# A change to a kernel

A Trainium2 kernel in raw Bass. Each change is traced through the code before it is run; then its result is given, and at the end why.

## The inputs

From the reference program:

~~~python
D_MODEL = 1024
BATCH = 1
SEQ = 2048
DEPTH = 1
CHUNK = 64
N_MIXERS = 3
PLE_DIM = 256
D_FF = 4 * D_MODEL
NORM_EPS = 1e-6
SSM_GROUP = 16
SSM_GROUPS = D_MODEL // SSM_GROUP
SSM_STATE = 64
DT_MIN = 1e-3
DT_MAX = 1e-1
CONV_WIDTH = 3
FOX_HEAD_DIM = 64
FOX_HEADS = D_MODEL // FOX_HEAD_DIM
Q_BLOCK = 128
N_SSM_LAYERS = len(range(0, DEPTH, N_MIXERS))
N_CONV_LAYERS = len(range(1, DEPTH, N_MIXERS))
N_FOX_LAYERS = len(range(2, DEPTH, N_MIXERS))
D_MIX = D_MODEL
EPS = 1e-6
NEG = -1e30
ATT_HEAD_DIM = 64
D_ATT = D_MIX // 4
ATT_HEADS = D_ATT // ATT_HEAD_DIM
ATT_LEFT_CHUNKS = 8
ATT_BAND = (ATT_LEFT_CHUNKS + 1) * CHUNK
MAX_REL = 128
N_REL = 2 * MAX_REL + 1
D_ML = D_MIX // 2
ML_HEADS = 4
ML_HEAD_DIM = D_ML // ML_HEADS
ML_CONV = 4
D_CONV = D_MIX - D_ATT - D_ML
CONV_WIDTH_2 = 31
IN_SIZES = (D_ATT, D_ATT, D_ATT, D_ATT,
            D_ML, D_ML, D_ML, D_ML, D_ML,
            ML_HEADS, ML_HEADS,
            D_CONV, D_CONV, D_CONV)
def setup_inputs(seed=0):
    out = dict(first_inputs(seed))
    for name, value in second_inputs(seed + 1).items():
        if name != "x":
            out[name + "_2"] = value
    return out
def setup_inputs(seed=0):
    import zlib
    import numpy as np
    out = dict(_drawn_inputs(seed))
    spreads = {}
    factors = {'norm_ple': 2.747, 'ssm_lam_re': 8.0, 'ml_b_i_2': 5.173}
    for name, (base, spread) in spreads.items():
        noise = np.random.default_rng([zlib.crc32(name.encode()), seed]).standard_normal(out[name].shape)
        drawn = base * np.exp(spread * noise) if base else spread * noise
        out[name] = __import__('jax').numpy.asarray(drawn.astype(out[name].dtype))
    for name, factor in factors.items():
        out[name] = (out[name] * factor).astype(out[name].dtype)
    return out
~~~

## The kernel

This version passes the check below. Parts that the changes do not touch are left out, as marked.

~~~python
from contextlib import ExitStack
import concourse.bass as bass
from concourse import mybir
ALU = mybir.AluOpType
ACT = mybir.ActivationFunctionType
AX = mybir.AxisListType
F32 = mybir.dt.float32
F32R = mybir.dt.float32r
P = 128
SEQ = 2048
D = 1024
EPS = 1e-6
# ... lines 13 to 31 left out
T = 16
# ... lines 33 to 40 left out
def s5_setup(nc, env, d, ctx):
# ... lines 42 to 50 left out
    rms = sb("s5_rms", [P, T])
# ... lines 52 to 82 left out
    with nc.Block() as block:
# ... lines 84 to 116 left out
        def _(act):
# ... lines 118 to 130 left out
            act.activation(rms[:], ss[:], ACT.Sqrt, scale=1.0 / D, bias=eps[:]).then_inc(rms_sqrt, 1)
# ... lines 132 to 137 left out
        def _(dve):
# ... lines 139 to 209 left out
            then(dve.reciprocal(ss[:], rms[:]))
# ... lines 211 to 537 left out
before = lambda j, by_act: sum(b == by_act for b in BY_ACT[:j])
# ... lines 539 to 1159 left out
def attention(nc, env, d, ctx):
# ... lines 1161 to 1192 left out
    def schedule(engine, stages, extra=None):
        def step(b, par, h, inside):
            for off, stage in stages:
                db, hh = (h + off) // A_HEADS, (h + off) % A_HEADS
                if inside:
                    stage(b + db, (par + db) % 2, hh, KT)
                elif 0 <= b + db < N_QB:
                    stage(b + db, (par + db) % 2, hh, min(b + db + 1, KT))
        for u in range(-2, 6 * A_HEADS):
            step(u // A_HEADS, u // A_HEADS % 2, u % A_HEADS, False)
            if extra:
                extra(u)
        with engine.Fori(3, N_QB // 2 - 1) as b2:
            for par in range(2):
                for h in range(A_HEADS):
                    step(2 * b2 + par, par, h, True)
        for u in range((N_QB - 2) * A_HEADS, N_QB * A_HEADS + 2):
            step(u // A_HEADS, u // A_HEADS % 2, u % A_HEADS, False)
    def need(engine, semaphore, value):
        if not isinstance(value, int) or value > 0:
            engine.wait_ge(semaphore, value)
    with nc.Block() as block:
# ... lines 1215 to 1253 left out
        def _(act):
# ... lines 1255 to 1284 left out
            schedule(act, [(1, weigh), (0, copy)], lambda u: rows.weights(act) if u == ROWS_AT + GateRows.N_SCANS else None)
        @block.vector
        def _(dve):
# ... lines 1288 to 1306 left out
            def scores(b, s, h, nb):
# ... lines 1308 to 1323 left out
            def output(b, s, h, nb):
# ... lines 1325 to 1340 left out
            schedule(dve, [(2, scores), (0, invert), (-1, output), (-2, gate)], extra)
        @block.tensor
        def _(pe):
# ... lines 1344 to 1351 left out
            def scores(b, s, h, nb):
# ... lines 1353 to 1377 left out
            def turn_output(b, s, h, nb):
# ... lines 1379 to 1383 left out
            schedule(pe, [(2, scores), (0, turn), (-1, values), (-2, turn_output)])
# ... lines 1385 to 1390 left out
class GateRows:
# ... lines 1392 to 1419 left out
    def weights(self, act):
# ... lines 1421 to 1469 left out
def mlstm_chunks(nc, env, d, ctx):
# ... lines 1471 to 1479 left out
    sc = sb("m_sc", [P, 2, 4 * H])
# ... lines 1481 to 1504 left out
    names = ("qp sc am dm s kt sd kw num upd c ad den rec h hm sq rn r h2 h3 x om").split()
    S = {n: sem(f"m_{n}_done") for n in names}
    (qp_done, sc_done, am_done, dm_done, s_done, kt_done, sd_done, kw_done, num_done, upd_done, c_done,
     ad_done, den_done, rec_done, h_done, hm_done, sq_done, rn_done, r_done, h2_done, h3_done, x_done, om_done) = S.values()
    ready, va_set, mask_set = sem("m_ready"), sem("m_va_set"), sem("m_mask_set")
    def schedule(engine, stages):
        def step(c, par, inside):
            for off, stage in stages:
                if inside or 0 <= c + off < N_MC:
                    stage(c + off, (par + off) % 2)
        for c in range(-2, 4):
            step(c, c % 2, False)
        with engine.Fori(2, N_MC // 2 - 1) as i:
            for par in range(2):
                step(2 * i + par, par, True)
        for c in range(N_MC - 2, N_MC + 4):
            step(c, c % 2, False)
    with nc.Block() as block:
        @block.sync
        def _(sp):
            for s in range(2):
                sp.sem_inc(st[s], 16)
            sp.dma_start(gain[:], d["ml_gain"]).then_inc(ld_g, 16)
            sp.wait_ge(rows.st, 32)
            def tokens(c):
                return bass.ds(c * MC if isinstance(c, int) else sp.snap(c * MC, min_val=0, max_val=SEQ - MC), MC)
            def load_values(c, s):
                src = d["tm"][tokens(c), 256:256 + M_W].rearrange("p (h n) -> p h n", h=H)
                sp.wait_ge(num_done, c + 1)
                sp.sem_inc(ready, 1)
                sp.wait_ge(upd_done, c + 1)
                sp.sem_inc(ready, 1)
                sp.dma_start(va[:, s, :, 0:P], src).then_inc(va_ld[s], 16)
            def load_keys(c, s):
                src_k, src_q = (d["fm"][M_QK.start + i * H:M_QK.start + (i + 1) * H, :, tokens(c)].rearrange("k p n -> p k n") for i in (1, 0))
                sp.wait_ge(kt_done, c + 1)
                sp.sem_inc(ready, 1)
                sp.dma_start(ks[:, s], src_k).then_inc(kq_ld[s], 16)
                sp.wait_ge(qp_done, c + 1)
                sp.sem_inc(ready, 1)
                sp.dma_start(qr[:, s], src_q).then_inc(kq_ld[s], 16)
            def load_gates(c, s):
                src = d["tm"][tokens(c), 256 + M_W:256 + 3 * M_W]
                sp.wait_ge(h3_done, c + 1)
                sp.sem_inc(ready, 1)
                sp.dma_start(oz[:, s], src).then_inc(oz_ld[s], 16)
            def load_rows(c, s):
                rows = d["rows"][:, :, tokens(c)].partition_broadcast(P)
                sp.wait_ge(am_done, c + 1)
                sp.sem_inc(ready, 1)
                sp.wait_ge(qp_done, c + 1)
                sp.sem_inc(ready, 1)
                sp.dma_start(bc[:, s], rows).then_inc(bc_ld[s], 16)
            def store(c, s):
                dst = d["mixed"][2:2 + H, :, tokens(c)].rearrange("k p n -> p k n")
                sp.wait_ge(om_done, c + 1)
                sp.dma_start(dst, om[:, s]).then_inc(st[s], 16)
            def step(c, par, inside):
                for off, transfer in ((2, load_values), (3, load_keys), (0, load_gates), (4, load_rows), (-3, store)):
                    if inside or 0 <= c + off < N_MC:
                        transfer(c + off, (par + off) % 2)
            for c in range(-4, 4):
                step(c, c % 2, False)
            with sp.Fori(2, N_MC // 2 - 2) as i:
                for par in range(2):
                    step(2 * i + par, par, True)
            for c in range(N_MC - 4, N_MC + 3):
                step(c, c % 2, False)
            for s in range(2):
                sp.wait_ge(st[s], 16 + 16 * (N_MC // 2))
        @block.gpsimd
        def _(pool):
            pool.memset(mask[:], 0.0).then_inc(mask_set, 1)
            pool.wait_ge(mask_set, 1)
            pool.affine_select(out=mask[:], in_=mask[:], compare_op=ALU.is_ge, fill=NEG, base=0,
                               pattern=[[1, MC]], channel_multiplier=-1).then_inc(mask_set, 1)
            pool.sem_inc(qp_done, 2)
            pool.sem_inc(hm_done, 2)
            pool.sem_inc(h3_done, 2)
            pool.wait_ge(tok_done, 3)
# ... lines 1585 to 1590 stand in the diff
                pool.wait_ge(bc_ld[s], 8 * c + (16 - 8 * s))
                pool.wait_ge(kq_ld[s], 16 * c + (32 - 16 * s))
                pool.wait_ge(num_done, c + 1)
                pool.tensor_tensor(qp[:, s], qr[:, s], bc[:, s, 1], ALU.mult).then_inc(qp_done, 1)
            def gate_o(c, s):
                pool.wait_ge(h_done, c + 2)
                pool.wait_ge(h2_done, c + 1)
                pool.wait_ge(oz_ld[s], 8 * c + (16 - 8 * s))
                pool.tensor_tensor(hm[:, s], hb[:, s], oz[:, s, 0:M_W].rearrange("p (h n) -> p h n", h=H),
                                   ALU.mult).then_inc(hm_done, 1)
            def gate_z(c, s):
                pool.wait_ge(h2_done, c + 3)
                pool.tensor_tensor(hz[:, s], hz[:, s], oz[:, s, M_W:].rearrange("p (h n) -> p h n", h=H),
                                   ALU.mult).then_inc(h3_done, 1)
            schedule(pool, [(1, scalars), (1, queries), (-1, gate_o), (-2, gate_z)])
        @block.scalar
        def _(act):
            act.preload_act_table_set("natural_log_exp_and_others")
            act.sem_inc(dm_done, 2)
            act.sem_inc(kw_done, 2)
            def weights(c, s):
                act.wait_ge(am_done, c + 3)
                act.wait_ge(sc_done, 2 * c + 2)
                act.wait_ge(sd_done, c + 1)
                for h in range(H):
                    step = act.activation(dm[:, s, h], am[:, s, h], ACT.Exp, bias=sc[:, s, h:h + 1])
                step.then_inc(dm_done, 1)
            def weighted_keys(c, s):
                act.wait_ge(kt_done, c + 3)
                act.wait_ge(upd_done, c + 1)
                for h in range(H):
                    step = act.activation(kw[:, s, h], kt_ps[:, h], ACT.Copy, scale=sc[:, s, 2 * H + h:2 * H + h + 1])
                step.then_inc(kw_done, 1)
            def denominators(c, s):
                act.wait_ge(num_done, c + 3)
                act.wait_ge(den_done, c + 1)
                act.activation(two(ad[:, s, :, None]), heads(n_ps)[:, :, :, P:CW], ACT.Abs).then_inc(ad_done, 1)
            def rms(c, s):
                act.wait_ge(hm_done, c + 3)
                for h in range(H):
                    step = act.activation(junk[:, h], hm[:, s, h], ACT.Square, accum_out=ssq[:, s, h:h + 1])
                step.then_inc(sq_done, 1)
                act.wait_ge(sq_done, c + 1)
# ... lines 1634 to 1640 stand in the diff
                dve.sem_inc(S[n], 2)
            dve.memset(va[:, :, :, P:CW], 1.0).then_inc(va_set, 1)
            dve.memset(state[:], 0.0).then_inc(c_done, 1)
            dve.sem_inc(h_done, 1)
            def exponents(c, s):
                dve.wait_ge(bc_ld[s], 8 * c + (16 - 8 * s))
                dve.wait_ge(dm_done, c + 1)
                dve.tensor_tensor(am[:, s], bc[:, s, 0], mask[:, None, :].to_broadcast([P, H, MC]), ALU.add).then_inc(am_done, 1)
            def scores(c, s):
                dve.wait_ge(s_done, c + 1)
                dve.wait_ge(dm_done, c + 3)
                dve.wait_ge(num_done, c + 1)
                dve.scalar_tensor_tensor(sd[:, s], s_ps[s][:], M_SCALE, dm[:, s], ALU.mult, ALU.mult).then_inc(sd_done, 1)
            def quotient(c, s):
                dve.wait_ge(ad_done, c + 1)
                dve.tensor_tensor(dn[:, s], ad[:, s], sc[:, s, H:2 * H], ALU.max).then_inc(den_done, 1)
                dve.wait_ge(den_done, c + 3)
                dve.reciprocal(rc[:, s], dn[:, s]).then_inc(rec_done, 1)
                dve.wait_ge(rec_done, c + 1)
                dve.wait_ge(hm_done, c + 1)
                dve.tensor_tensor(two(hb[:, s]), heads(n_ps)[:, :, :, 0:P],
                                  two(rc[:, s, :, None]).to_broadcast([P, 2, 2, P]), ALU.mult).then_inc(h_done, 1)
            def new_state(c, s):
                dve.wait_ge(upd_done, c + 3)
                dve.wait_ge(sc_done, 2 * c + 2)
                dve.wait_ge(c_done, c + 1)
                for h in range(H):
                    step = dve.scalar_tensor_tensor(state[:, h], state[:, h], sc[:, s, 3 * H + h:3 * H + h + 1], head(u_ps, h),
                                                    ALU.mult, ALU.add)
                step.then_inc(c_done, 1)
            def normalise(c, s):
                dve.wait_ge(r_done, c + 1)
                dve.wait_ge(x_done, c + 1)
                dve.tensor_tensor(hz[:, s], hm[:, s], rr[:, s, :, None].to_broadcast([P, H, P]), ALU.mult).then_inc(h2_done, 1)
            def output(c, s):
                dve.wait_ge(x_done, c + 3)
                dve.wait_ge(st[s], 8 * c + (16 - 8 * s))
                dve.tensor_tensor(om[:, s], x_ps[:], gain[:, :, None].to_broadcast([P, H, MC]), ALU.mult).then_inc(om_done, 1)
            dve.wait_ge(ld_g, 16)
            dve.wait_ge(mask_set, 2)
            dve.wait_ge(turned, 2)
            t = x_ps[:].rearrange("p a b -> p (a b)")[:, 0:3 * H * N_MC].rearrange("p (c n) -> p c n", n=3 * H)
# ... lines 1683 to 1689 stand in the diff
                pe.sem_inc(S[n], 2)
            pe.wait_ge(va_set, 1)
            pe.wait_ge(rows.spread, 1)
            pe.wait_ge(rows.a_done, 7)
            pe.wait_ge(rows.set, 3)
            tok_ps = x_ps[:].rearrange("p a b -> p (a b)")
            for c in range(N_MC):
                for i, r in enumerate((rows.A, rows.C, rows.E)):
                    at = (3 * c + i) * H
                    last = pe.transpose(tok_ps[:, at:at + H], r[:, c * MC:(c + 1) * MC], ident[0:H, 0:H])
            last.then_inc(turned, 1)
            pe.matmul(kt_ps[:].rearrange("p a b -> p (a b)")[:, 0:H * N_MC], rows.one[:], rows.dd[:].rearrange("p h c -> p (h c)"),
                      start=True, stop=True).then_inc(turned, 1)
            pe.wait_ge(tok_done, 3)
            def key_products(c, s):
                pe.wait_ge(kq_ld[s], 16 * c + (32 - 16 * s))
                pe.wait_ge(sd_done, c + 1)
                for h in range(H):
                    last = pe.matmul(s_ps[s][:, h], ks[:, s, h], qr[:, s, h], start=True, stop=True)
                last.then_inc(s_done, 1)
                pe.wait_ge(kw_done, c + 2)
                for h in range(H):
                    last = pe.transpose(kt_ps[:, h], ks[:, s, h], ident[:])
                last.then_inc(kt_done, 1)
            def numerators(c, s):
                pe.wait_ge(va_ld[s], 8 * c + (16 - 8 * s))
                pe.wait_ge(sd_done, c + 3)
                pe.wait_ge(qp_done, c + 3)
                pe.wait_ge(c_done, c + 1)
                pe.wait_ge(h_done, c + 1)
                for h in range(H):
                    pe.matmul(head(n_ps, h), sd[:, s, h], va[:, s, h], start=True, stop=False)
                    last = pe.matmul(head(n_ps, h), qp[:, s, h], state[:, h], start=False, stop=True)
                last.then_inc(num_done, 1)
                pe.wait_ge(kw_done, c + 3)
                for h in range(H):
                    last = pe.matmul(head(u_ps, h), kw[:, s, h], va[:, s, h], start=True, stop=True)
                last.then_inc(upd_done, 1)
            def turn_output(c, s):
                pe.wait_ge(h3_done, c + 3)
                pe.wait_ge(om_done, c) if not isinstance(c, int) or c > 0 else None
# ... lines 1731 to 1737 stand in the diff
OT = P
N_OT = SEQ // OT
def finish(nc, env, d, ctx):
    sb, ps, sem = tools(nc, ctx)
    ident, eps = env["ident"], env["eps"]
    z = sb("cv_z", [P, C_TILES, SEQ])
    acc = sb("cv_acc", [P, C_TILES, SEQ])
    par = sb("cv_par", [P, 2, C_TILES])
    ones = sb("cv_ones", [P, P])
    sq = sb("cv_sq", [P, 2, C_TILES, CN])
    ln, rr = sb("cv_ln", [P, 2, CN]), sb("cv_rr", [P, 2, CN])
    wr = sb("o_wr", [P, 2, D])
    wh, wl = sb("o_wh", [P, KD, D], F32R), sb("o_wl", [P, KD, D], F32R)
    m = sb("o_m", [P, 2, KD, OT])
    mh, ml = sb("o_mh", [P, 2, KD, OT], F32R), sb("o_ml", [P, 2, KD, OT], F32R)
    x = sb("o_x", [P, 2, KD, OT])
    y = sb("o_y", [P, 2, D])
    y_ps = [ps(f"o_y_ps{i}", [P, 2, D // 2]) for i in range(2)]
    x_ps = [ps(f"o_x_ps{i}", [P, 2, D // 2]) for i in range(2)]
    m_ps, v_ps = x_ps
    ld_a, ld_z, ld_p, ones_set, mean, xc_done, sq_done, var, ln_done, r_done, y_norm, s_done, out_done, st_c = (
        sem(f"cv_{n}") for n in ("ld_a ld_z ld_p ones_set mean xc_done sq_done var ln_done r_done y_norm s_done "
                                 "out_done st").split())
    ld_w, ld_m, ld_x, st = ([sem(f"o_{n}{s}") for s in range(2)] for n in ("ld_w", "ld_m", "ld_x", "st"))
    wh_done, wl_done, mh_done, ml_done, y_done, add_done, turned, ready, xs_copied = (
        sem(f"o_{n}") for n in ("wh_done", "wl_done", "mh_done", "ml_done", "y_done", "add_done", "turned", "ready", "xs_copied"))
    with nc.Block() as block:
        @block.sync
        def _(sp):
            for s in range(2):
                sp.sem_inc(st[s], 16)
            sp.dma_start(acc[:], d["cva"].rearrange("k p n -> p k n")).then_inc(ld_a, 16)
            sp.dma_start(par[:], d["cv_par"]).then_inc(ld_p, 16)
            sp.wait_ge(ld_a, 16)
            w = d["w_out"].rearrange("(k p) n -> k p n", p=P)
            for k in range(KD):
                if k >= 2:
                    sp.wait_ge(wl_done, k - 1)
                sp.dma_start(wr[:, k % 2], w[k]).then_inc(ld_w[k % 2], 16)
                if k == 1:
                    sp.dma_start(z[:], d["fm"][C_Z].rearrange("k p n -> p k n")).then_inc(ld_z, 16)
            sp.wait_ge(out_done, C_TILES)
            sp.dma_start(d["mixed"][6:6 + C_TILES].rearrange("k p n -> p k n"), acc[:]).then_inc(st_c, 16)
            sp.wait_ge(st_c, 16)
            def load(c, s):
                at = bass.ds(c * OT if isinstance(c, int) else sp.snap(c * OT, min_val=0, max_val=SEQ - OT), OT)
                src_m, src_x = (d[n][:, :, at].rearrange("k p n -> p k n") for n in ("mixed", "x2"))
                sp.wait_ge(ml_done, c + 1)
                sp.sem_inc(ready, 1)
                sp.dma_start(m[:, s], src_m).then_inc(ld_m[s], 16)
                sp.wait_ge(turned, c + 1)
                sp.sem_inc(ready, 1)
                sp.dma_start(x[:, s], src_x).then_inc(ld_x[s], 16)
            def store(c, s):
                dst = d["out"][bass.ds(c * OT if isinstance(c, int) else sp.snap(c * OT, min_val=0, max_val=SEQ - OT), OT)]
                sp.wait_ge(add_done, c + 1 + 2)
                sp.sem_inc(ready, 1)
                sp.dma_start(dst, y[:, s]).then_inc(st[s], 16)
            for c in range(2):
                load(c, c)
            with sp.Fori(0, N_OT // 2 - 1) as i:
                for s in range(2):
                    load(2 * i + (2 + s), s)
                    store(2 * i + s, s)
            for s in range(2):
                store(N_OT - 2 + s, s)
            for s in range(2):
                sp.wait_ge(st[s], 16 + 16 * (N_OT // 2))
        @block.scalar
        def _(act):
            def square(i):
                act.wait_ge(xc_done, C_TILES * (i + 1))
                if i >= 2:
                    act.wait_ge(var, i - 1)
                act.activation(sq[:, i % 2], acc[:, :, i * CN:(i + 1) * CN], ACT.Square).then_inc(sq_done, 1)
            def weights(k):
                act.wait_ge(ld_w[k % 2], 16 * (k // 2) + 16)
                act.copy(wh[:, k], wr[:, k % 2]).then_inc(wh_done, 1)
            act.preload_act_table_set("natural_log_exp_and_others")
            for i in range(-1, N_CN):
                if i + 1 < N_CN:
                    square(i + 1)
                if i >= 0:
# ... lines 1821 to 1826 left out
                    weights(i)
# ... lines 1828 to 1831 left out
            for k in range(N_CN, KD):
                weights(k)
# ... lines 1834 to 2030 left out
~~~

## The check

Each version is built for the chip and then run in the instruction-level simulator with its race detector on. The run must end, and the outputs must be finite and agree with the reference within bounds. A version can fail by a data race, a semaphore race, a deadlock, NaN or inf, wrong values, a read of memory that it has not written, or a refusal by the build. The simulator fills memory that was never written with NaN and refuses most reads of bytes that still belong to an earlier tile.

## Change 1, to the kernel above

~~~diff
--- before.py
+++ after.py
@@ -1585,6 +1585,8 @@
             def scalars(c, s):
                 pool.wait_ge(kw_done, c + 1)
                 pool.wait_ge(den_done, c + 1)
+                if not (isinstance(c, int) and c == 0):
+                    pool.wait_ge(c_done, c)
                 pool.tensor_copy(sc[:, s, 0:3 * H], tok[:, bass.ds(c, 1)].rearrange("p o n -> p (o n)")).then_inc(sc_done, 1)
                 pool.tensor_copy(sc[:, s, 3 * H:], dec[:, :, bass.ds(c, 1)].rearrange("p h o -> p (h o)")).then_inc(sc_done, 1)
             def queries(c, s):
@@ -1634,7 +1636,7 @@
                 act.activation(ln[:, s], ssq[:, s], ACT.Ln, bias=eps[:], scale=1.0 / P).then_inc(rn_done, 1)
                 act.wait_ge(rn_done, c + 1)
                 act.activation(rr[:, s], ln[:, s], ACT.Exp, scale=-0.5).then_inc(r_done, 1)
-            schedule(act, [(1, weights), (0, denominators), (1, weighted_keys), (-1, rms)])
+            schedule(act, [(1, weights), (1, weighted_keys), (0, denominators), (-1, rms)])
         @block.vector
         def _(dve):
             for n in ("am", "sd", "den", "h2"):
@@ -1683,7 +1685,7 @@
             dve.tensor_copy(tok[:, :, 0:2 * H], t[:, :, 0:2 * H]).then_inc(tok_done, 1)
             dve.tensor_scalar(tok[:, :, 2 * H:], t[:, :, 2 * H:], M_SCALE, None, ALU.mult).then_inc(tok_done, 1)
             dve.tensor_copy(dec[:], kt_ps[:].rearrange("p a b -> p (a b)")[:, 0:H * N_MC].rearrange("p (h c) -> p h c", h=H)).then_inc(tok_done, 1)
-            schedule(dve, [(-2, normalise), (2, exponents), (0, new_state), (0, quotient), (1, scores), (-4, output)])
+            schedule(dve, [(-2, normalise), (2, exponents), (1, scores), (0, quotient), (0, new_state), (-4, output)])
         @block.tensor
         def _(pe):
             for n in ("kt", "num", "upd", "x"):
@@ -1731,7 +1733,7 @@
                 for h in range(H):
                     last = pe.transpose(x_ps[:, h], hz[:, s, h], ident[:])
                 last.then_inc(x_done, 1)
-            schedule(pe, [(0, numerators), (1, key_products), (-3, turn_output)])
+            schedule(pe, [(1, key_products), (0, numerators), (-3, turn_output)])
 C_TILES = 2
 CN = 512
 N_CN = SEQ // CN
~~~

### Trace

1. The diff, in order.
 - Pool `scalars(c)` gains `wait_ge(c_done, c)` except at integer 0, before the two writes of `sc[:, s]`.
 - ACT swaps `denominators(c)` (n_ps to ad) with `weighted_keys(c+1)` (kt_ps to kw).
 - DVE turns `new_state(c), quotient(c), scores(c+1)` into `scores(c+1), quotient(c), new_state(c)` (state, u_ps, sc, n_ps, s_ps, sd).
 - PE puts `key_products(c+1)` (s_ps, kt_ps) ahead of `numerators(c)` (n_ps, u_ps).

2. Counts. kt, num, upd, x, qp, hm, h3, dm, kw, am, sd, den and h2 start at 2, so stage c leaves c+3. c_done and h_done start at 1 and stage c leaves c+2. s, ad, rec, r and om start at 0. sc_done gains 2 per chunk.

3. Is the added wait right? `scalars(c)` overwrites the slot of c-2. `c_done >= c` means `new_state(c-2)`, the last reader of `sc[..., 3H+h]`. c=1 asks for 1, given by the state memset; c=2 asks for 2, given by `new_state(0)`; c=9 asks for 9, given by `new_state(7)`. den_done no longer implies new_state, and this line replaces that. The other readers are covered by `kw_done >= c+1` (ACT, strict FIFO, weights before weighted_keys) and `den_done >= c+1`. Only DVE increments c_done, so no rival increment meets it.

4. Does `quotient(c)` still know that `sc[:, s, H:2H]` was written? Its former neighbour waited for `sc_done >= 2c+2`. Now `ad_done >= c+1` comes from ACT, which passed that wait in `weights(c)` one step earlier. The order holds through ACT, including the last chunk, where no `scores(c+1)` runs.

5. State and u_ps after the DVE swap. `new_state(c)` waits `upd_done >= c+3`, so `numerators(c)` has finished reading state and writing u_ps. `numerators(c+1)` waits `c_done >= c+2` and `h_done >= c+2` before it reads state or rewrites n_ps or u_ps. Both remain explicit.

6. `scores(c+1)` now runs before `quotient(c)`. It overwrites the sd slot of c-1, read by `numerators(c-1)`: `num_done >= c+2` covers it. Its inputs need `s_done >= c+2` and `dm_done >= c+4`. Later use of dm waits sd_done, as before.

7. PE swap. `key_products(c+1)` writes `s_ps[s]` after `sd_done >= c+2` (`scores(c-1)`), and kt_ps after `kw_done >= c+3` (`weighted_keys(c)`). Did some consumer of kt_done lean on `numerators(c)`? `weighted_keys(c+1)` overwrites kw of c-1 under `upd_done >= c+2`. `load_keys(c+3)` overwrites ks after kt_done and qr after qp_done as well. `load_values` has its own num and upd waits. `queries(c+1)` overwrites qp of c-1 under `num_done >= c+2`. None leaned on it.

8. ACT swap. kw_done(c+1) no longer implies `denominators(c)`. n_ps is rewritten only after h_done(c), which followed ad_done(c). ad is overwritten after `den_done >= c+1`. ACT and DVE reads of n_ps are separated by the ad_done wait, so no bank meeting arises there.

9. Cycle within a step c? PE `key_products(c+1)` needs scores(c-1) and weighted_keys(c), both step c-1 or earlier. Pool `scalars(c+1)` needs kw(c-1), den(c-1), c_done(c-1). ACT weights(c+1) needs scalars(c+1); weighted_keys(c+1) needs key_products(c+1); denominators(c) needs numerators(c), which needs scores(c), new_state(c-1), kw(c), all earlier. DVE scores(c+1) needs the first PE and ACT stages, quotient(c) needs ad(c), new_state(c) needs upd(c). `turn_output(c-3)` waits for `output(c-4)`, DVE's last stage in step c; nothing before that in DVE needs this turn. The graph is acyclic.

10. First trips. Step -2: exponents(0). Step -1: scalars(0) needs kw, den >= 1 and has 2; key_products(0) needs sd >= 1, kw >= 2; weights(0) needs am 3, sc 2; scores(0) needs s 1, dm 3. Step 0: scalars(1) needs c_done 1; numerators(0) needs c_done and h_done 1, sd, qp and kw 3. Everything is supplied.

11. Sync queue. Its step c waits at most for `queries(c+2)` and `output(c-3)`, both in compute step c+1. Those need keys c+2 (sync step c-1), values c+1 (c-1) and rows c+3 (c-1), all already issued. The final steps drop absent stages on every engine alike; the new wait at the last chunk asks for N_MC-1, left by new_state(N_MC-3).

12. DMA counts: `bc_ld` reloads wait for both readers, `va_ld` and `oz_ld` for theirs. The first kq_ld DMA of c+2 follows kt_done(c), so PE has already seen the full count that `queries(c)` wants; the swap does not alter that relation.

13. Weighed: the riskiest access is the pool overwrite of `sc[:, s, 3 * H:]` against new_state, closed by `pool.wait_ge(c_done, c)`. No unsupplied wait or exposed buffer was found, so the version is expected to pass.

Verdict before the run: it passes the check (chance of passing: 92 in 100).

### Result

The version passed the check.

## Why change 1 passed

A near version failed with a data race:

~~~text
RaceCondition: Single-core race (core 0)
READ(m_sc) without proper synchronization with prior op WRITE(m_sc) which is Pool instruction #726, but this READ is only synchronized with Pool instructions through #723.
Prior Instruction I-12175 :  PL TensorCopy out=[dt.float32@m_sc_set+12:[[32, 128], [1, 4]]] in=[dt.float32@m_dec_set+2:[[64, 128], [16, 4]]]  update:S[m_sc_done]++1
[cut]
~~~

From that version to this one:

~~~diff
--- before.py
+++ after.py
@@ -1586,4 +1586,6 @@
                 pool.wait_ge(kw_done, c + 1)
                 pool.wait_ge(den_done, c + 1)
+                if not (isinstance(c, int) and c == 0):
+                    pool.wait_ge(c_done, c)
                 pool.tensor_copy(sc[:, s, 0:3 * H], tok[:, bass.ds(c, 1)].rearrange("p o n -> p (o n)")).then_inc(sc_done, 1)
                 pool.tensor_copy(sc[:, s, 3 * H:], dec[:, :, bass.ds(c, 1)].rearrange("p h o -> p (h o)")).then_inc(sc_done, 1)
~~~

The easiest place to break is the reuse of `sc[:, s]` by Pool. `scalars(c)` overwrites the slot of chunk c-2, whose decay columns are read by `new_state(c-2)`. In the earlier passing kernel DVE ran `new_state` before `quotient`, so `pool.wait_ge(den_done, c + 1)` also implied that `new_state(c-2)` was done. The new DVE order puts `quotient` first and `new_state` after it, so `den_done` no longer says so. `pool.wait_ge(c_done, c)` does: `c_done` starts at 1 and `new_state(c-2)` brings it to c.

The near version lacks only that wait. Its message names a Pool write at `m_sc_set+12` reading `m_dec_set+2`. Offset 12 is column 3H of slot 0 and dec offset 2 is chunk 2, so the write is the second copy of `scalars(2)`. The printed part of the message does not name the reader. It is likely `new_state(0)`, whose `sc_done` wait asks only for 2. The skipped case c = 0 has no predecessor, and c = 1 asks for 1, which the `state` memset gives.

The deciding rule comes from the code and the message: a write that reuses a slot must be ordered after the slot's last reader.

On a chip. No chip run of this version is shown, and a pass in the simulator leaves that open.

The trace in hindsight. The forecast was right. Step 3 decided it: it names `new_state(c-2)` as the reader that `den_done` stopped covering and the `c_done` wait as the replacement, and the near version's race fits that account. Recounted, `new_state(0)` leaves `c_done` at 2, which `scalars(2)` asks for, and `new_state(7)` leaves 9, which `scalars(9)` asks for. Step 4's chain through `ad_done` and `weights(c)` also holds. The pass settles, for the simulator, the acyclic order argued in steps 9 to 11.

To carry over. When stages on one engine are reordered, check each semaphore whose wait elsewhere also covered an earlier stage on that engine. For a double-buffered slot, confirm that the overwriting stage still waits for the last reader's own semaphore or for one that implies it, and count it for the first reused chunk.
